# A change to a kernel

A Trainium2 kernel in raw Bass. Each change is traced through the code before it is run; then its result is given, and at the end why.

## The inputs

From the reference program:

~~~python
D_MODEL = 1024
BATCH = 1
SEQ = 256
DEPTH = 2
GRID_W = 64
CTX_LEN = 256
D_MIX = D_MODEL
HEAD_DIM = 64
CONV_CH = D_MIX // 4
CONV_K = 3
ATT_HEADS = D_MIX // 2 // HEAD_DIM
ATT_KV_HEADS = 2
ATT_GROUP = ATT_HEADS // ATT_KV_HEADS
WINDOW = 128
BLOCK = 128
GLA_HEADS = D_MIX // 4 // HEAD_DIM
GLA_DK = HEAD_DIM
GLA_DV = HEAD_DIM
GLA_RANK = 16
GLA_NORMALIZER = 16.0
GLA_CHUNK = 32
D_FF = ((8 * D_MODEL + 3 * 256 - 1) // (3 * 256)) * 256
N_MOD = 6
ROPE_BASE = 10000.0
EPS = 1e-6
COL_SIZES = (CONV_CH, CONV_CH, CONV_CH,
             ATT_HEADS * HEAD_DIM, ATT_KV_HEADS * HEAD_DIM, ATT_KV_HEADS * HEAD_DIM,
             GLA_HEADS * GLA_DK, GLA_HEADS * GLA_DK, GLA_HEADS * GLA_DV, GLA_HEADS * GLA_DV,
             2 * GLA_RANK)
N_IN = sum(COL_SIZES)
COL_SPLITS = tuple(int(v) for v in np.cumsum(COL_SIZES)[:-1])
N_MEM = 256
MLSTM_HEADS = 4
MLSTM_HEAD_DIM = D_MODEL // 16
MLSTM_WIDTH = MLSTM_HEADS * MLSTM_HEAD_DIM
MLSTM_CHUNK = 64
MLSTM_CONV = 4
def setup_inputs(seed=0):
    out = dict(first_inputs(seed))
    for name, value in second_inputs(seed + 1).items():
        if name != "x":
            out[name + "_2"] = value
    return out
def setup_inputs(seed=0):
    import zlib
    import numpy as np
    out = dict(_drawn_inputs(seed))
    spreads = {}
    factors = {'attn_sink': 3.886,
     'gla_norm_g': 3.989,
     'mlstm_b_i_2': 51.435,
     'conf_ln_b_2': 3.094,
     'norm_xattn_w_2': 3.54,
     'norm_final_w_2': 8.481,
     'mlstm_norm_w_2': 3.621}
    for name, (base, spread) in spreads.items():
        noise = np.random.default_rng([zlib.crc32(name.encode()), seed]).standard_normal(out[name].shape)
        drawn = base * np.exp(spread * noise) if base else spread * noise
        out[name] = __import__('jax').numpy.asarray(drawn.astype(out[name].dtype))
    for name, factor in factors.items():
        out[name] = (out[name] * factor).astype(out[name].dtype)
    return out
~~~

## The kernel

This version passes the check below. Parts that the changes do not touch are left out, as marked.

~~~python
from contextlib import ExitStack
import numpy as np
import concourse.bass as bass
from concourse import mybir
F32 = mybir.dt.float32
F32R = mybir.dt.float32r
U8 = mybir.dt.uint8
ALU = mybir.AluOpType
ACT = mybir.ActivationFunctionType
AX = mybir.AxisListType
P = 128
D = 1024
KT = D // P
T = 256
TT = T // P
EPS = 1e-6
DEPTH = 2
FF = 2816
FT = FF // P
HD = 64
N_EXP = 8
PIECE = 2048
SLOTS = 6
SPLITS = 3
AHEAD = 2
FFN_PIECES = FT + 2 * FT // 4
MOD_PIECES = 6 * D // 256
EARLY = 8
NEG = -1.0e30
# ... lines 30 to 33 left out
    at, n = {}, 0
    for layer in range(DEPTH):
# ... lines 36 to 38 left out
    for layer in range(DEPTH):
# ... lines 40 to 43 left out
        at[name, 0] = (n, n + width)
# ... lines 45 to 63 left out
    at = [n for n, kind in enumerate(kinds) if kind == "split"]
    return at[s] if s < len(at) else s - len(at) + len(kinds)
def build(nc, A, y_out):
    with ExitStack() as ctx:
        place = {"at": -(-nc.sbuf_base // 32) * 32}
        def sb(name, shape, dt=F32, over=None):
# ... lines 70 to 76 left out
        hT = sb("hT", [P, KT, 2 * T])
        h_lo = sb("h_lo", [P, KT, 2 * T], F32R, over="hT")
        mixT = sb("mixT", [P, KT, 2 * T])
        mix_lo = sb("mix_lo", [P, KT, 2 * T], F32R, over="mixT")
        a_hi = sb("a_hi", [P, KT, 2 * T], F32R)
        Z = sb("Z", [P, FT * 2 * T])
        Zr = sb("Zr", [P, FT * 2 * T], F32R, over="Z")
        tok = sb("tok", [P, 4 * 384])
# ... lines 85 to 96 left out
        sc = sb("sc", [P, 96])
# ... lines 98 to 100 left out
        bank = [psum[:, i, :] for i in range(8)]
        Zt = Z[:, :].rearrange("p (f n) -> p f n", n=2 * T)
        hflat = hT[:, :, :].rearrange("p a b -> p (a b)")
        mixflat = mixT[:, :, :].rearrange("p a b -> p (a b)")
        def const(name, lo=0, hi=None):
            a, b = CONST[name]
            return cst[:, a + lo:(b if hi is None else a + hi)]
        def v(name, layer=0, lo=0, hi=None):
            a, b = VEC[name, layer]
            return vec[:, a + lo:(b if hi is None else a + hi)]
        sems, seen = {}, {}
        def sem(name):
            if name not in sems:
                sems[name] = ctx.enter_context(nc.semaphore(name))
            return sems[name]
        def await_next(e, name, n=1):
            k = seen[e.engine, name] = seen.get((e.engine, name), 0) + n
            e.wait_ge(sem(name), k)
        def base(e, name):
            return seen.get((e.engine, name), 0)
        def advance(e, name, n):
            seen[e.engine, name] = base(e, name) + n
        def link(e, ins):
            name = f"own_{str(e.engine).split('.')[-1]}"
            ins.then_inc(sem(name), 1)
            await_next(e, name)
# ... lines 127 to 162 left out
        def mm(pe, *args, last_of=None, **kw):
            ins = pe.matmul(*args, **kw)
            if last_of:
                ins.then_inc(sem(last_of), 1)
            elif stream["release"]:
                ins.then_inc(sem("piece_used"), 1)
                stream["release"] = False
            return ins
# ... lines 171 to 254 left out
        def act_squares(act, n0, n1):
            for k in range(KT):
                act.activation(hT[:, k, n0:n1], xT[:, k, n0:n1], ACT.Square).then_inc(sem("squared"), 1)
        def act_norm(act, n0, n1, segments, split=True, squares=True):
# ... lines 259 to 263 left out
            act.activation(rs, rs, ACT.Exp, scale=-0.5).then_inc(sem("inverse_rms"), 1)
            for k in range(KT if split else 0):
# ... lines 266 to 271 left out
                act.activation(a_hi[:, k, n0:n1], hT[:, k, n0:n1], ACT.Copy).then_inc(sem("h_rounded"), 1)
# ... lines 273 to 289 left out
        def act_split_mix(act, kts, n):
            for k in range(kts):
                act.activation(a_hi[:, k, 0:n], mixT[:, k, 0:n], ACT.Copy).then_inc(sem("mix_rounded"), 1)
# ... lines 293 to 298 left out
        def hid(f, part, of=None):
            at = f * 2 * T + part * T
            return (Zr if of is None else of)[:, at:at + T]
        def pe_ffn(pe, run, off=0, first=False):
            for f in range(FT):
# ... lines 304 to 306 left out
                for half in range(2):
                    for k in range(KT):
                        if first and f == 0 and half == 0:
                            await_next(pe, "h_split")
                        for i, (wp, ap) in enumerate(THREE):
                            last = k == KT - 1 and i == 2
                            mm(pe, bank[2 * (f % 2) + half][:, 0:T],
                               w[wp][:, k * 256 + half * P:k * 256 + (half + 1) * P],
                               h(ap, k, off, off + T), start=k == 0 and i == 0, stop=last,
                               last_of="up" if last and half else None)
                stream["release"] = True
            for q in range(2 * FT):
# ... lines 319 to 323 left out
                for d in range(4):
                    if f == 0 and half == 1:
                        pe.wait_ge(sem("down_added"), run * 8 + d + 1)
                    for i, (wp, ap) in enumerate(THREE):
                        last = f == FT - 1 and i == 2
# ... lines 329 to 332 left out
        def act_ffn(act, run):
            for f in range(FT + 1):
# ... lines 335 to 341 left out
                if f >= 1:
                    act.wait_ge(sem("hidden_full"), run * FT + f)
                    act.activation(hid(f - 1, 0), hid(f - 1, 1, Z), ACT.Copy).then_inc(sem("hidden_rounded"), 1)
            for j in range(FT // 2):
                split_ahead(act, "act")
        def dve_ffn(dve, run, off, gains):
# ... lines 348 to 357 left out
            for j in range(FT // 2):
                split_ahead(dve, "dve")
                if j not in (FT // 4, FT // 2 - 1):
                    continue
                half = int(j > FT // 4)
                for q in range(4 * half, 4 * half + 4):
# ... lines 364 to 485 stand in the diff
        def act_log_sigmoid(act, t):
            await_next(act, "neg_abs")
            link(act, act.activation(t, t, ACT.Exp))
            act.activation(t, t, ACT.Ln, bias=1.0).then_inc(sem("log1p"), 1)
# ... lines 490 to 508 left out
        def pe_mod_piece(pe, m):
# ... lines 510 to 512 left out
            for k in range(KT):
                q = slice(k % 4 * 32, k % 4 * 32 + 32)
                mm(pe, bank[6 + m % 2][q, 0:256], c_mat[:, k, :], w[:, k * 256:(k + 1) * 256], start=k < 4, stop=k >= 4,
                   last_of="mod_sums" if k == KT - 1 else None)
            stream["release"] = True
        def act_mod_rows(act, m, first, rows_at):
            act.wait_ge(sem("mod_sums"), m + 1)
            act.activation(rows_at[:, m - first, :], bank[6 + m % 2][:, 0:256], ACT.Copy).then_inc(sem("mod_rows"), 1)
        def pe_mod_columns(pe, first, n, rows_at):
            pe.wait_ge(sem("mod_rows"), first + n)
            for m in range(first, first + n):
                for j in range(2):
                    mm(pe, bank[7][:, 256 + 4 * m + 2 * j:258 + 4 * m + 2 * j], rows_at[:, m - first, j * P:(j + 1) * P],
                       const("pair"), start=True, stop=True,
                       last_of="mod_columns" if m == first + n - 1 and j == 1 else None)
        def dve_mod_take(dve, first, n):
# ... lines 529 to 534 left out
            for i, name in ((0, "norm1"), (1, "norm2")):
                lo = 8 + 24 * i
# ... lines 537 to 571 left out
        def pe_mod_heads(pe, i):
            if i < len(IN_HEADS[0]):
                pe_mod_piece(pe, IN_HEADS[0][i])
            if i == len(IN_HEADS[0]) + 1:
                pe_mod_columns(pe, EARLY, IN_HEADS[0].stop - EARLY, rows_a)
        def act_mod_heads(act, i):
            if 0 < i <= len(IN_HEADS[0]):
                act_mod_rows(act, IN_HEADS[0][i - 1], EARLY, rows_a)
        def dve_mod_heads(dve, i):
            if i == len(IN_HEADS[0]) + 2:
                await_next(dve, "mod_columns")
                dve_mod_take(dve, EARLY, IN_HEADS[0].stop - EARLY)
# ... lines 584 to 591 left out
        def pe_rope(pe, layer):
            for j in range(5):
                if j >= 4:
                    await_next(pe, "rotated_read")
                mm(pe, bank[j % 4][:, 0:T], const("rot"), Zt[:, 6 + j, 0:T], start=True, stop=True,
                   last_of="rotated")
# ... lines 598 to 605 left out
        def dve_rope_conv(dve, layer):
            for j in range(5):
                await_next(dve, "rotated")
                z, t = Zt[:, 6 + j, 0:T], hT[:, j, 0:T]
                dve.tensor_tensor(t, bank[j % 4][:, 0:T], const("sin"), ALU.mult).then_inc(sem("rotated_read"), 1)
# ... lines 611 to 615 left out
            for c in range(2):
# ... lines 617 to 621 left out
                for j in (1, 2):
                    link(dve, dve.scalar_tensor_tensor(y, U[:, c, 0:ns, j:T + j], w(j), y, ALU.mult, ALU.add))
# ... lines 624 to 650 stand in the diff
        gE = [Z[:, (2 + i) * 1024:(3 + i) * 1024].rearrange("p (c n) -> p c n", c=2) for i in range(2)]
        gA = Z[:, 19 * 512 - 1024:19 * 512 + 1024].rearrange("p (t h n) -> p t h n", t=4, h=4)
        gK = Z[:, 4096:4352].rearrange("p (c n) -> p c n", c=2)
        gKt = Z[:, 4352:4608]
# ... lines 655 to 660 left out
        def pe_gla_gates(pe, layer):
            for t in range(4):
                for d in range(2):
                    ps = bank[t][:, d * 256:(d + 1) * 256]
                    mm(pe, ps, lr_ones[0:17, d, t * P:(t + 1) * P], gate_w[:, layer, d, :], start=True, stop=True,
                       last_of="gates" if d == 1 else None)
            for half in range(2):
                await_next(pe, "log_gates")
                for d in range(2):
                    for c in range(2):
                        for t in (2 * half, 2 * half + 1):
                            mm(pe, bank[4 + 2 * d + c][:, t * P:(t + 1) * P],
                               gG[:, t, d * 256 + c * P:d * 256 + (c + 1) * P],
                               const("tri" if d == 0 else "tri_r"), start=True, stop=True,
                               last_of="decays" if t == 3 else None)
# ... lines 676 to 686 left out
        def dve_gla_gates(dve, layer):
# ... lines 688 to 697 left out
            for g, t_abs in halves:
                await_next(dve, "log1p")
                dve.scalar_tensor_tensor(g, t_abs, -1.0 / 16, g, ALU.mult, ALU.add).then_inc(sem("log_gates"), 1)
# ... lines 701 to 744 left out
        def act_gla_levels(act, layer):
            n = 2 * T if layer == 0 else T
            for i, (l, d) in enumerate(gla_steps()):
                await_next(act, "level_decay")
                e = gE[i % 2][:, :, 0:n]
                act.activation(e, e, ACT.Exp).then_inc(sem("level_exp"), 1)
# ... lines 751 to 905 left out
        def act_gla_norm(act, layer):
# ... lines 907 to 912 left out
            for c in range(2):
                await_next(act, "gla_mean_square")
                link(act, act.activation(gR[:, c, 0:n], bank[4 + c][:, 0:n], ACT.Ln, bias=EPS))
                act.activation(gR[:, c, 0:n], gR[:, c, 0:n], ACT.Exp, scale=-0.5).then_inc(sem("gla_rms"), 1)
            for c in range(2):
                act.activation(gSi[:, c, 0:n], Zt[:, 15 + c, 0:n], ACT.Silu).then_inc(sem("gla_silu"), 1)
# ... lines 919 to 942 left out
        FC = sc[:, 76:84].rearrange("p (t c) -> p t c", t=2)
        BH = Z[:, 18 * 512:18 * 512 + 1536].rearrange("p (h n) -> p h n", h=4)
        FOX_B = [BH, Z[:, 0:1536].rearrange("p (h n) -> p h n", h=4)]
        def mv(t, h):
            return tok[:, t * 768 + h * HD:t * 768 + (h + 1) * HD]
        def fv(t, h):
            return tok[:, t * 768 + 256 + h * HD:t * 768 + 256 + (h + 1) * HD]
        def z2(i):
            return Zt[:, i, 0:T]
# ... lines 952 to 973 left out
        def dve_convs(dve, layer):
            spread = len(B2_WHO) - 4
            def step(g):
# ... lines 977 to 982 left out
                if g == 3:
                    dve.wait_ge(sem("product_out_dve"), base(dve, "product_in_dve"))
# ... lines 985 to 1011 left out
        def pe_b2_gates_ln(pe, layer):
            for c in range(2):
                mm(pe, bank[2][:, 0:T], const("mean"), z2(6 + c), start=c == 0, stop=c == 1,
                   last_of="ln_mean" if c == 1 else None)
# ... lines 1016 to 1019 left out
            for c in range(2):
                await_next(pe, "ln_squared")
                mm(pe, bank[3][:, 0:T], const("mean"), z2(8 + c), start=c == 0, stop=c == 1,
                   last_of="ln_var" if c == 1 else None)
            phase_end(pe)
        def act_b2_gates_ln(act, layer):
            act_log_sigmoid(act, sc[:, 0:24].rearrange("p (t c) -> p t c", t=2))
            for c in range(2):
                await_next(act, "ln_centred")
                act.activation(z2(8 + c), z2(6 + c), ACT.Square).then_inc(sem("ln_squared"), 1)
            await_next(act, "ln_var")
            link(act, act.activation(hT[:, 4, 0:T], bank[3][:, 0:T], ACT.Ln, bias=EPS, scale=4.0))
            act.activation(hT[:, 4, 0:T], hT[:, 4, 0:T], ACT.Exp, scale=-0.5).then_inc(sem("ln_rms"), 1)
# ... lines 1033 to 1039 left out
        def dve_b2_gates_ln(dve, layer):
            bias = v("gate_b", layer).unsqueeze(1).to_broadcast([P, 2, 16])
# ... lines 1042 to 1063 left out
        def dve_decay_columns(dve, B, f0, i0):
            for j in range(4):
# ... lines 1066 to 1069 left out
                if i0 is not None:
                    link(dve, ins)
                    i = [SG[:, t, i0 + j:i0 + j + 1] for t in range(2)]
                    dve.scalar_tensor_tensor(B[:, j, 0:P], const("ident"), i[0], B[:, j, 0:P], ALU.mult, ALU.add)
                    dve.scalar_tensor_tensor(B[:, j, 256:384], const("ident"), i[1], B[:, j, 256:384],
                                             ALU.mult, ALU.add)
        def decay_pairs(B, j, q):
            if q == 0:
                return [(const("tri"), B[:, j, 0:P], P)]
# ... lines 1079 to 1110 stand in the diff
                mm(pe, bank[c][:, 0:T], const("head_mean"), z2(8 + c), start=True, stop=True, last_of="m_mean_square")
            phase_end(pe)
        def act_m_norm(act, layer):
            for c in range(2):
                act.activation(z2(8 + c), z2(6 + c), ACT.Square).then_inc(sem("m_squared"), 1)
                act.activation(z2(4 + c), z2(4 + c), ACT.Sigmoid).then_inc(sem("m_gate"), 1)
            for c in range(2):
                await_next(act, "m_mean_square")
                link(act, act.activation(hT[:, 4 + c, 0:T], bank[c][:, 0:T], ACT.Ln, bias=EPS))
                act.activation(hT[:, 4 + c, 0:T], hT[:, 4 + c, 0:T], ACT.Exp, scale=-0.5).then_inc(sem("m_rms"), 1)
# ... lines 1121 to 1131 left out
        def x_groups(layer):
            g = []
            for j in range(2):
                g += feature_major([z2(2 * j), z2(2 * j + 1)], 0, T, float(P) ** -0.5)
            for j in range(2):
                g += feature_major([z2(4 + 2 * j), z2(5 + 2 * j)], T, 2 * T)
# ... lines 1138 to 1148 stand in the diff
        TOP = sc[:, 48:50].rearrange("p (t e) -> p t e", t=2)
        CMP = mixT[:, 0, 0:128].rearrange("p (t i j) -> p t i j", t=2, i=N_EXP)
        EQ = mixT[:, 1, 0:16].rearrange("p (t e) -> p t e", t=2)
        POS = sc[:, 52:72].rearrange("p (t e) -> p t e", t=2)
# ... lines 1153 to 1203 left out
        def act_router(act):
            await_next(act, "logits_below_max")
            act.activation(EX[:, :, :], EX[:, :, :], ACT.Exp).then_inc(sem("logits_exp"), 1)
            phase_end(act)
        def pe_router(pe):
# ... lines 1209 to 1216 left out
            for b, last in ((1, "tri"), (2, "ones")):
                mm(pe, bank[b][:, 0:N_EXP], const("ones"), RK[:, 0, :], start=True, stop=False)
                mm(pe, bank[b][:, 0:N_EXP], const(last), RK[:, 1, :], start=False, stop=True,
                   last_of="choice_counts" if b == 2 else None)
# ... lines 1221 to 1247 left out
        def act_gather(act, pre, r, i):
# ... lines 1249 to 1252 left out
            act.activation(place_w[i], bank[3][:, 0:T], ACT.Copy).then_inc(sem(pre + "_gates_placed"), 1)
# ... lines 1254 to 1311 left out
        def act_expert(act, pre, r, i, it):
# ... lines 1313 to 1326 left out
            for j in range(PAIRS):
                split_ahead(act, "act", it=it)
                if j == PAIRS // 2 + 1:
                    act.wait_ge(sem(pre + "_down"), r * 2 + 1)
                    act.activation(y_e[:, 0:512], bank[4], ACT.Copy).then_inc(sem(pre + "_y_copied"), 1)
                    act_gather(act, pre, r + 1, 1 - i)
            act.wait_ge(sem(pre + "_down"), r * 2 + 2)
            act.activation(y_e[:, 512:1024], bank[5], ACT.Copy).then_inc(sem(pre + "_y_copied"), 1)
# ... lines 1335 to 1410 left out
        def _(sp):
            sp.dma_start(c_in[:, :], A["c"]).then_inc(sem("c_in"), 16)
            sp.dma_start(cst[:, 0:N_FIRST], A["constants"][:, 0:N_FIRST]).then_inc(sem("consts_in"), 16)
            def load(n, s):
                src = A["stream"][n] if isinstance(n, int) else A["stream"][bass.ds(n, 1)].rearrange("o p c -> (o p) c")
                sp.dma_start(ring[:, s, :], src).then_inc(sem(f"piece_in_{s}"), 16)
            for n in range(2 * SLOTS):
# ... lines 1418 to 1425 left out
                if n == EARLY:
                    sp.dma_start(cst[:, N_FIRST:N_CONST], A["constants"][:, N_FIRST:N_CONST]).then_inc(sem("rest_in"), 16)
                    sp.dma_start(Z[:, 0:2 * LEVELS * P], A["level_masks"]).then_inc(sem("rest_in"), 16)
# ... lines 1429 to 1446 left out
            sp.dma_start(y_out, hT[:, :, 0:T]).then_inc(sem("y_stored"), 16)
            sp.wait_ge(sem("y_stored"), 16)
        @block.tensor
        def _(pe):
            for layer in range(DEPTH):
                n = 2 * T if layer == 0 else T
                if layer == 0:
                    pe_first(pe)
                else:
                    pe_norm(pe, 0, 2 * T)
# ... lines 1457 to 1463 stand in the diff
                pe_gla_out(pe, layer)
                pe_gla_norm(pe, layer)
                pe_products(pe, out_groups(KT, n, gate_gain(layer, 0), 2), "mix_split", "dve")
# ... lines 1467 to 1475 left out
            for layer in range(DEPTH):
                pe_norm(pe, 0, T)
# ... lines 1478 to 1494 stand in the diff
                pe_norm(pe, 0, T)
                if layer == 0:
# ... lines 1497 to 1510 left out
        def _(act):
            for layer in range(DEPTH):
                n = 2 * T if layer == 0 else T
                if layer == 0:
                    act_first(act)
                act_norm(act, 0, 2 * T, b1_segments(layer, 0, 2 * T), squares=layer > 0)
# ... lines 1517 to 1523 stand in the diff
                act_gla_out(act, layer)
                act_gla_norm(act, layer)
# ... lines 1526 to 1536 left out
            for layer in range(DEPTH):
                act_norm(act, 0, T, b2_seg("norm_mix", layer))
                act_outs[layer] = base(act, "product_in_act")
# ... lines 1540 to 1549 stand in the diff
                phase_end(act)
# ... lines 1551 to 1557 stand in the diff
                phase_end(act)
                act_norm(act, 0, T, b2_seg("norm_ffn", layer))
# ... lines 1560 to 1574 left out
        def _(dve):
            for layer in range(DEPTH):
# ... lines 1577 to 1580 left out
                if layer == 0:
                    dve.wait_ge(sem("rest_in"), 48)
                    link(dve, dve.tensor_copy(lvl_mask[:, :, :].rearrange("p l n -> p (l n)"), Z[:, 0:2 * LEVELS * P]))
                dve.memset(lr_ones, 1.0).then_inc(sem("masks_taken"), 1)
# ... lines 1585 to 1591 stand in the diff
                dve_gla_out(dve, layer)
                dve_gla_norm(dve, layer)
# ... lines 1594 to 1604 left out
            for k in range(KT):
                dve.tensor_copy(xT[:, k, 0:T], hT[:, k, 0:T])
            phase_end(dve)
            for layer in range(DEPTH):
                dve_norm(dve, 0, T, b2_seg("norm_mix", layer))
# ... lines 1610 to 1619 stand in the diff
                phase_end(dve)
# ... lines 1621 to 1627 stand in the diff
                phase_end(dve)
                dve_norm(dve, 0, T, b2_seg("norm_ffn", layer))
# ... lines 1630 to 1643 left out
                    phase_end(dve)
            dve_norm(dve, 0, T, [(0, T, (lambda k: v("final2", 0, k, k + 1)), None)], split=False)
# ... lines 1646 to 1651 stand in the diff
EXPERT_PHASES = 41
B1_PHASES = 18
def constants():
# ... lines 1655 to 1673 left out
    after = np.where(r[None, :] >= r[:, None], 0.0, NEG)
# ... lines 1675 to 1693 left out
def by_columns(w, width=256):
    k, n = w.shape
    return w.reshape(k // P, P, n // width, width).transpose(2, 1, 0, 3).reshape(-1, P, PIECE)
# ... lines 1697 to 1708 left out
def rows(x):
    x = np.asarray(x).reshape(1, -1)
    return np.broadcast_to(x, (P, x.shape[1]))
def kernel(**inputs):
# ... lines 1713 to 1715 left out
    pieces = []
    mods = np.concatenate([by_columns(i["w_mod"][l]) for l in range(DEPTH)], 0)
    heads = np.array([64 * h + k for t in range(4) for h in (t, t + 4) for k in range(64)])
    for l in range(DEPTH):
# ... lines 1720 to 1729 stand in the diff
        w = i["w_in_2"][l]
        w = np.concatenate([w[:, 1288:1544], w[:, 1032:1288], w[:, 0:512], w[:, 1024:1032], w[:, 3080:3088],
                            np.zeros((D, 240), np.float32), w[:, 512:1024], w[:, 1544:3080]], 1)
# ... lines 1733 to 1771 left out
    def turned(x):
# ... lines 1773 to 1777 left out
    A = {}
    for name, a in arrays.items():
        A[name] = nc.dram_tensor(f"in_{name}", a.shape, mybir.dt.from_np(a.dtype), kind="ExternalInput").ap()
# ... lines 1781 to 1785 left out
~~~

## The check

Each version is built for the chip and then run in the instruction-level simulator with its race detector on. The run must end, and the outputs must be finite and agree with the reference within bounds. A version can fail by a data race, a semaphore race, a deadlock, NaN or inf, wrong values, a read of memory that it has not written, or a refusal by the build. The simulator fills memory that was never written with NaN and refuses most reads of bytes that still belong to an earlier tile.

## Change 1, to the kernel above

~~~diff
--- before.py
+++ after.py
@@ -364,122 +364,153 @@
                     dve.wait_ge(sem("down"), run * 8 + q + 1)
                     ps, x = bank[4 + q % 4][:, 0:T], xT[:, q, off:off + T]
                     dve.scalar_tensor_tensor(x, ps, gains(q), x, ALU.mult, ALU.add).then_inc(sem("down_added"), 1)
-        BUF, TURN, MIX = 4, 2, 3
-        S = [hT[:, i, 0:512] for i in range(BUF)]
-        PT = [hT[:, BUF + i, 0:512] for i in range(2)]
-        def pe_attention(pe, units, between=lambda i: None):
-            n = len(units)
+        BUF, TURN, MIX = 3, 2, 3
+        def s_buf(pair, i, e):
+            w = pair["nk"] + 2
+            return hflat[:, (2 * (i % BUF) + e) * w:(2 * (i % BUF) + e + 1) * w]
+        def pt_buf(pair, j, e):
+            at = (2 * (j % 2) + e) * 512
+            return Z[:, at:at + 512] if pair["sinks"] else hflat[:, 2048 + at // 2:2304 + at // 2]
+        def cols(i, of):
+            at = (i % BUF) * 12 + 2 * of
+            return sc[:, at:at + 2]
+        MAX, NEG_MAX, DEN, FLOOR, NEG_DEN, INV = range(6)
+        def pe_attention(pe, pairs, between=lambda i: None):
+            n = len(pairs)
             s_rd, p_rdy, pt_cp, o_cp = (base(pe, x) for x in ("scores_read", "probs", "probs_turned", "heads_out"))
             for i in range(n + MIX):
                 if i < n:
-                    u = units[i]
-                    if i >= 2:
-                        pe.wait_ge(sem("scores_read"), s_rd + i - 1)
-                    for j, (l, r, m) in enumerate(u["scores"]):
-                        last = j == len(u["scores"]) - 1
-                        mm(pe, bank[(6 if u["apart"] else 0) + i % 2][:, 0:m], l, r, start=j == 0, stop=last,
-                           last_of="scores" if last and not u["apart"] else None)
-                    if u["apart"]:
-                        l, r = u["apart"]
-                        mm(pe, bank[i % 2][:, 0:u["nk"]], l, r, start=True, stop=True, last_of="scores")
+                    p = pairs[i]
+                    if i >= 1:
+                        pe.wait_ge(sem("scores_read"), s_rd + 2 * i)
+                    for j in range(len(p["scores"][0])):
+                        for e in range(2):
+                            l, r, m = p["scores"][e][j]
+                            last = j == len(p["scores"][0]) - 1
+                            mm(pe, bank[(6 if p["apart"] else 0) + e][:, 0:m], l, r, start=j == 0, stop=last,
+                               last_of="scores" if last and not p["apart"] else None)
+                    for e in range(2 if p["apart"] else 0):
+                        l, r = p["apart"][e]
+                        mm(pe, bank[e][:, 0:p["nk"]], l, r, start=True, stop=True, last_of="scores")
                 if 0 <= i - TURN < n:
-                    u, j = units[i - TURN], i - TURN
-                    pe.wait_ge(sem("probs"), p_rdy + j + 1)
-                    if j >= 2:
-                        pe.wait_ge(sem("probs_turned"), pt_cp + j - 1)
-                    for b in range(u["nk"] // P):
-                        ins = pe.transpose(bank[2 + j % 2][:, b * P:(b + 1) * P],
-                                           S[j % BUF][:, b * P:(b + 1) * P], const("ident"))
-                    ins.then_inc(sem("turned"), 1)
+                    p, j = pairs[i - TURN], i - TURN
+                    if j >= 1:
+                        pe.wait_ge(sem("probs_turned"), pt_cp + 2 * j)
+                    for e in range(2):
+                        pe.wait_ge(sem("probs"), p_rdy + 2 * j + e + 1)
+                        for b in range(p["nk"] // P):
+                            ins = pe.transpose(bank[2 + e][:, b * P:(b + 1) * P],
+                                               s_buf(p, j, e)[:, b * P:(b + 1) * P], const("ident"))
+                        ins.then_inc(sem("turned"), 1)
                 if i >= MIX:
-                    u, j = units[i - MIX], i - MIX
-                    pe.wait_ge(sem("probs_turned"), pt_cp + j + 1)
+                    p, j = pairs[i - MIX], i - MIX
+                    pe.wait_ge(sem("probs_turned"), pt_cp + 2 * j + 2)
                     if j >= 2:
                         pe.wait_ge(sem("heads_out"), o_cp + j - 1)
-                    lo, hi = u["rows"]
-                    for b, vt in enumerate(u["v"]):
-                        last = b == len(u["v"]) - 1
-                        mm(pe, bank[4 + j % 2][lo:hi, 0:P], vt, PT[j % 2][:, b * P:(b + 1) * P],
-                           start=b == 0, stop=last, last_of="mixed" if last else None)
+                    nb = p["nk"] // P
+                    for b in range(nb):
+                        for e in range(2):
+                            rows_, at = p["place"][e]
+                            mm(pe, bank[4 + j % 2][rows_, at], p["v"][e][b], pt_buf(p, j, e)[:, b * P:(b + 1) * P],
+                               start=b == 0, stop=b == nb - 1, last_of="mixed" if b == nb - 1 and e else None)
                 between(i)
-            for x in ("scores_read", "probs", "probs_turned", "heads_out"):
-                advance(pe, x, n)
-        def act_attention(act, units, between=lambda i: None):
-            n = len(units)
-            nm, td, mx = (base(act, x) for x in ("neg_max", "turned", "mixed"))
+            advance(pe, "scores_read", 2 * n)
+            advance(pe, "probs", 2 * n)
+            advance(pe, "probs_turned", 2 * n)
+            advance(pe, "heads_out", n)
+        def act_attention(act, pairs, between=lambda i: None):
+            n = len(pairs)
+            nm, td, mx, sk = (base(act, x) for x in ("neg_max", "turned", "mixed", "sink_put"))
             for i in range(n + MIX):
                 if i < n:
-                    u = units[i]
-                    col = (i % BUF) * 8
+                    p = pairs[i]
                     act.wait_ge(sem("neg_max"), nm + i + 1)
-                    if u["apart"]:
-                        act.activation(sc[:, col + 3:col + 4], sc[:, col + 1:col + 2], ACT.Exp)
-                        act.activation(S[i % BUF][:, 0:u["nk"]], S[i % BUF][:, 0:u["nk"]], ACT.Exp,
-                                       bias=sc[:, col + 1:col + 2]).then_inc(sem("exps"), 1)
-                    else:
-                        if u["sink"] is not None:
-                            act.activation(sc[:, col + 3:col + 4], u["sink"], ACT.Exp, bias=sc[:, col + 1:col + 2])
-                        act.activation(S[i % BUF][:, 0:u["nk"]], S[i % BUF][:, 0:u["nk"]], ACT.Exp,
-                                       bias=sc[:, col + 1:col + 2], accum_out=sc[:, col + 2:col + 3])\
+                    if p["apart"]:
+                        act.activation(cols(i, FLOOR), cols(i, NEG_MAX), ACT.Exp)
+                    for e in range(2):
+                        neg = cols(i, NEG_MAX)[:, e:e + 1]
+                        if p["apart"]:
+                            s = s_buf(p, i, e)[:, 0:p["nk"]]
+                            act.activation(s, s, ACT.Exp, bias=neg).then_inc(sem("exps"), 1)
+                            continue
+                        if p["sinks"]:
+                            act.wait_ge(sem("sink_put"), sk + 2 * i + e + 1)
+                        s = s_buf(p, i, e)[:, 0:p["nk"] + (1 if p["sinks"] else 0)]
+                        act.activation(s, s, ACT.Exp, bias=neg, accum_out=cols(i, DEN)[:, e:e + 1])\
                            .then_inc(sem("exps"), 1)
                 if 0 <= i - TURN < n:
-                    u, j = units[i - TURN], i - TURN
-                    act.wait_ge(sem("turned"), td + j + 1)
+                    p, j = pairs[i - TURN], i - TURN
                     if j >= 2:
                         act.wait_ge(sem("mixed"), mx + j - 1)
-                    act.activation(PT[j % 2][:, 0:u["nk"]], bank[2 + j % 2][:, 0:u["nk"]], ACT.Copy)\
-                       .then_inc(sem("probs_turned"), 1)
+                    for e in range(2):
+                        act.wait_ge(sem("turned"), td + 2 * j + e + 1)
+                        act.activation(pt_buf(p, j, e)[:, 0:p["nk"]], bank[2 + e][:, 0:p["nk"]], ACT.Copy)\
+                           .then_inc(sem("probs_turned"), 1)
                 if i >= MIX:
-                    u, j = units[i - MIX], i - MIX
+                    p, j = pairs[i - MIX], i - MIX
                     act.wait_ge(sem("mixed"), mx + j + 1)
-                    lo, hi = u["rows"]
-                    act.activation(u["out"], bank[4 + j % 2][lo:hi, 0:P], ACT.Copy)\
+                    act.activation(p["out"], bank[4 + j % 2][:, 0:p["out"].shape[-1]], ACT.Copy)\
                        .then_inc(sem("heads_out"), 1)
                 between(i)
-            for x in ("neg_max", "turned", "mixed"):
-                advance(act, x, n)
-        def dve_attention(dve, units, between=lambda i: None):
-            n = len(units)
+            advance(act, "neg_max", n)
+            advance(act, "turned", 2 * n)
+            advance(act, "mixed", n)
+            if pairs[0]["sinks"]:
+                advance(act, "sink_put", 2 * n)
+        def dve_attention(dve, pairs, between=lambda i: None):
+            n = len(pairs)
             so, ex, td = (base(dve, x) for x in ("scores", "exps", "turned"))
             for i in range(n + 1):
                 if i < n:
-                    u = units[i]
-                    col = (i % BUF) * 8
-                    dve.wait_ge(sem("scores"), so + i + 1)
-                    if i >= BUF:
-                        dve.wait_ge(sem("turned"), td + i - BUF + 1)
-                    src = bank[6 + i % 2] if u["apart"] else bank[i % 2]
-                    ins = dve.tensor_tensor_reduce(S[i % BUF][:, 0:u["nk"]], src[:, 0:u["nk"]], u["mask"], 1.0,
-                                                   u["init"], ALU.add, ALU.max, sc[:, col:col + 1])
-                    if u["apart"]:
+                    p = pairs[i]
+                    for e in range(2):
+                        dve.wait_ge(sem("scores"), so + 2 * i + (2 if p["apart"] else e + 1))
+                        if i >= BUF:
+                            dve.wait_ge(sem("turned"), td + 2 * (i - BUF) + e + 1)
+                        src = bank[(6 if p["apart"] else 0) + e][:, 0:p["nk"]]
+                        ins = dve.tensor_tensor_reduce(s_buf(p, i, e)[:, 0:p["nk"]], src, p["mask"], 1.0, p["init"][e],
+                                                       ALU.add, ALU.max, cols(i, MAX)[:, e:e + 1])
+                        if not p["apart"]:
+                            ins.then_inc(sem("scores_read"), 1)
+                    if p["apart"]:
                         link(dve, ins)
                     else:
-                        ins.then_inc(sem("scores_read"), 1)
-                        await_next(dve, "scores_read")
-                    dve.tensor_scalar(sc[:, col + 1:col + 2], sc[:, col:col + 1], -1.0, None, ALU.mult)\
-                       .then_inc(sem("neg_max"), 1)
+                        await_next(dve, "scores_read", 2)
+                    dve.tensor_scalar(cols(i, NEG_MAX), cols(i, MAX), -1.0, None, ALU.mult).then_inc(sem("neg_max"), 1)
                 if i >= 1:
-                    u, j = units[i - 1], i - 1
-                    col = (j % BUF) * 8
-                    den = sc[:, col + 2:col + 3]
-                    Sj = S[j % BUF][:, 0:u["nk"]]
-                    dve.wait_ge(sem("exps"), ex + j + 1)
-                    if u["apart"]:
-                        ins = dve.tensor_tensor_reduce(Sj, bank[j % 2][:, 0:u["nk"]], Sj, HD ** -0.5, 0.0, ALU.mult,
-                                                       ALU.add, den)
-                        ins.then_inc(sem("scores_read"), 1)
-                        await_next(dve, "scores_read")
-                        link(dve, dve.tensor_scalar(sc[:, col + 4:col + 5], den, -1.0, None, ALU.mult))
-                        link(dve, dve.tensor_tensor(den, den, sc[:, col + 4:col + 5], ALU.max))
-                        link(dve, dve.tensor_tensor(den, den, sc[:, col + 3:col + 4], ALU.max))
-                    elif u["sink"] is not None:
-                        link(dve, dve.tensor_tensor(den, den, sc[:, col + 3:col + 4], ALU.add))
-                    link(dve, dve.reciprocal(sc[:, col + 5:col + 6], den))
-                    dve.tensor_scalar(Sj, Sj, sc[:, col + 5:col + 6], None, ALU.mult).then_inc(sem("probs"), 1)
+                    p, j = pairs[i - 1], i - 1
+                    den = cols(j, DEN)
+                    for e in range(2 if p["apart"] else 0):
+                        s = s_buf(p, j, e)[:, 0:p["nk"]]
+                        dve.wait_ge(sem("exps"), ex + 2 * j + e + 1)
+                        dve.tensor_tensor_reduce(s, bank[e][:, 0:p["nk"]], s, HD ** -0.5, 0.0, ALU.mult, ALU.add,
+                                                 den[:, e:e + 1]).then_inc(sem("scores_read"), 1)
+                    if p["apart"]:
+                        await_next(dve, "scores_read", 2)
+                        link(dve, dve.tensor_scalar(cols(j, NEG_DEN), den, -1.0, None, ALU.mult))
+                        link(dve, dve.tensor_tensor(den, den, cols(j, NEG_DEN), ALU.max))
+                        link(dve, dve.tensor_tensor(den, den, cols(j, FLOOR), ALU.max))
+                    dve.wait_ge(sem("exps"), ex + 2 * j + 2)
+                    link(dve, dve.reciprocal(cols(j, INV), den))
+                    for e in range(2):
+                        s = s_buf(p, j, e)[:, 0:p["nk"]]
+                        dve.tensor_scalar(s, s, cols(j, INV)[:, e:e + 1], None, ALU.mult).then_inc(sem("probs"), 1)
                 between(i)
             between(n + 1)
-            for x in ("scores", "exps", "turned"):
-                advance(dve, x, n)
+            advance(dve, "scores", 2 * n)
+            advance(dve, "exps", 2 * n)
+            advance(dve, "turned", 2 * n)
+        def pool_sinks(pool, pairs, after):
+            for other in ("pe", "act", "dve"):
+                pool.wait_ge(sem(f"phase_{other}"), after)
+            td = base(pool, "turned")
+            for i, p in enumerate(pairs):
+                for e in range(2):
+                    if i >= BUF:
+                        pool.wait_ge(sem("turned"), td + 2 * (i - BUF) + e + 1)
+                    pool.tensor_copy(s_buf(p, i, e)[:, p["nk"]:p["nk"] + 1], p["sinks"][e])\
+                        .then_inc(sem("sink_put"), 1)
+            advance(pool, "turned", 2 * len(pairs))
         def dve_log_sigmoid_a(dve, z, t):
             link(dve, dve.tensor_scalar(t, z, -1.0, None, ALU.mult))
             dve.tensor_tensor(t, t, z, ALU.min).then_inc(sem("neg_abs"), 1)
@@ -624,27 +655,26 @@
                 link(dve, dve.tensor_tensor(mixT[:, c, 0:ns * T].rearrange("p (s n) -> p s n", s=ns), y, seg(2),
                                             ALU.mult))
             phase_end(dve)
-        def b1_units(layer):
-            units = []
+        HALVES = (slice(0, HD), slice(HD, P))
+        def b1_pairs(layer):
+            pairs = []
             for s in range(2 if layer == 0 else 1):
-                for h in range(8):
-                    g, t = divmod(h, 4)
-                    r0 = g * HD
+                for t in range(4):
                     for q in range(TT):
-                        tq = s * T + q * P
+                        at = slice(s * T + q * P, s * T + (q + 1) * P)
                         keys = (0, 2 * T) if s == 0 else (T, 2 * T)
                         nk = keys[1] - keys[0]
                         if s == 0:
                             mask = const("masks", 0, 512) if q == 1 else const("masks", 384, 896)
                         else:
                             mask = const("masks", 128, 384)
-                        units.append(dict(apart=None,
-                            scores=[(Zt[r0:r0 + HD, 6 + t, tq:tq + P], Zt[r0:r0 + HD, 10, keys[0]:keys[1]], nk)],
-                            nk=nk, mask=mask, init=v("sink", layer, h, h + 1), sink=v("sink", layer, h, h + 1),
-                            v=[tok[:, b * 384 + g * HD:b * 384 + (g + 1) * HD] for b in range(keys[0] // P, keys[1] // P)],
-                            rows=((h % 2) * HD, (h % 2 + 1) * HD),
-                            out=mixT[(h % 2) * HD:(h % 2 + 1) * HD, 2 + h // 2, tq:tq + P]))
-            return units
+                        sinks = [v("sink", layer, h, h + 1) for h in (t, t + 4)]
+                        pairs.append(dict(apart=None, nk=nk, mask=mask, init=sinks, sinks=sinks,
+                            scores=[[(Zt[r, 6 + t, at], Zt[r, 10, keys[0]:keys[1]], nk)] for r in HALVES],
+                            v=[[tok[:, b * 384 + g * HD:b * 384 + (g + 1) * HD] for b in range(keys[0] // P, keys[1] // P)]
+                               for g in range(2)],
+                            place=[(r, slice(0, P)) for r in HALVES], out=mixT[:, 2 + t, at]))
+            return pairs
         gB = [hflat[:, d * 1024:(d + 1) * 1024].rearrange("p (c n) -> p c n", c=2) for d in range(2)]
         gG = hflat[:, 2048:4096].rearrange("p (t c) -> p t c", t=4)
         gM = [Z[:, i * 1024:(i + 1) * 1024].rearrange("p (c n) -> p c n", c=2) for i in range(2)]
@@ -1079,32 +1109,28 @@
             return [(const("tri"), B[:, j, P:384], 256), (const("ones"), B[:, j, 0:P], P)]
         def causal(q):
             return const("masks", 512, 640) if q == 0 else const("masks", 384, 640)
-        def fox_units():
-            units = []
-            for h in range(8):
-                part, j = divmod(h, 4)
-                r = slice((h % 2) * HD, (h % 2 + 1) * HD)
+        def fox_pairs():
+            pairs = []
+            for c in range(4):
                 for q in range(TT):
-                    nk = (q + 1) * P
-                    units.append(dict(apart=None,
-                        scores=[(Zt[r, 10 + h // 2, q * P:(q + 1) * P], Zt[r, 14 + h // 2, 0:nk], nk)]
-                               + decay_pairs(FOX_B[part], j, q),
-                        nk=nk, mask=causal(q), init=3 * NEG, sink=None,
-                        v=[fv(t, h) for t in range(q + 1)], rows=(r.start, r.stop),
-                        out=mixT[r, 4 + h // 2, q * P:(q + 1) * P]))
-            return units
-        def mlstm_units():
-            units = []
-            for h in range(4):
-                r = slice((h % 2) * HD, (h % 2 + 1) * HD)
+                    nk, at = (q + 1) * P, slice(q * P, (q + 1) * P)
+                    pairs.append(dict(apart=None, nk=nk, mask=causal(q), init=[3 * NEG] * 2, sinks=None,
+                        scores=[[(Zt[r, 10 + c, at], Zt[r, 14 + c, 0:nk], nk)]
+                                + decay_pairs(FOX_B[c // 2], 2 * (c % 2) + e, q) for e, r in enumerate(HALVES)],
+                        v=[[fv(t, 2 * c + e) for t in range(q + 1)] for e in range(2)],
+                        place=[(r, slice(0, P)) for r in HALVES], out=mixT[:, 4 + c, at]))
+            return pairs
+        def mlstm_pairs():
+            pairs = []
+            for c in range(2):
                 for q in range(TT):
-                    nk = (q + 1) * P
-                    units.append(dict(
-                        apart=(Zt[r, h // 2, q * P:(q + 1) * P], Zt[r, 2 + h // 2, 0:nk]),
-                        scores=decay_pairs(BH, h, q), nk=nk, mask=causal(q), init=FC[:, q, h:h + 1], sink=None,
-                        v=[mv(t, h) for t in range(q + 1)], rows=(r.start, r.stop),
-                        out=Zt[r, 6 + h // 2, q * P:(q + 1) * P]))
-            return units
+                    nk, at = (q + 1) * P, slice(q * P, (q + 1) * P)
+                    pairs.append(dict(nk=nk, mask=causal(q), init=[FC[:, q, 2 * c + e:2 * c + e + 1] for e in range(2)],
+                        sinks=None, apart=[(Zt[r, c, at], Zt[r, 2 + c, 0:nk]) for r in HALVES],
+                        scores=[decay_pairs(BH, 2 * c + e, q) for e in range(2)],
+                        v=[[mv(t, 2 * c + e) for t in range(q + 1)] for e in range(2)],
+                        place=[(r, slice(0, P)) for r in HALVES], out=Zt[:, 6 + c, at]))
+            return pairs
         def pe_m_norm(pe, layer):
             for c in range(2):
                 await_next(pe, "m_squared")
@@ -1138,11 +1164,12 @@
             for j in range(2):
                 g += token_major([tok[:, t * 768 + 256 * j:t * 768 + 256 * (j + 1)] for t in range(2)], 2)
             return g
-        def x_units():
-            return [dict(apart=None, scores=[(Zt[:, h, q * P:(q + 1) * P], z2(4 + h), T)], nk=T,
-                         mask=const("masks", 128, 384), init=3 * NEG, sink=None,
-                         v=[tok[:, t * 768 + h * P:t * 768 + (h + 1) * P] for t in range(2)], rows=(0, P),
-                         out=mixT[:, h, q * P:(q + 1) * P]) for h in range(4) for q in range(TT)]
+        def x_pairs():
+            return [dict(apart=None, nk=T, mask=const("masks", 128, 384), init=[3 * NEG] * 2, sinks=None,
+                         scores=[[(Zt[:, h, q * P:(q + 1) * P], z2(4 + h), T)] for q in range(TT)],
+                         v=[[tok[:, t * 768 + h * P:t * 768 + (h + 1) * P] for t in range(2)]] * 2,
+                         place=[(slice(0, P), slice(q * P, (q + 1) * P)) for q in range(TT)],
+                         out=mixT[:, h, 0:T]) for h in range(4)]
         LG = sc[:, 0:16].rearrange("p (t e) -> p t e", t=2)
         RK = sc[:, 16:32].rearrange("p (t e) -> p t e", t=2)
         EX = sc[:, 32:48].rearrange("p (t e) -> p t e", t=2)
@@ -1457,7 +1484,7 @@
                 pe_products(pe, b1_groups(layer), "h_split")
                 phase_end(pe)
                 pe_rope(pe, layer)
-                pe_attention(pe, b1_units(layer), (lambda i: pe_mod_heads(pe, i)) if layer == 0 else lambda i: None)
+                pe_attention(pe, b1_pairs(layer), (lambda i: pe_mod_heads(pe, i)) if layer == 0 else lambda i: None)
                 phase_end(pe)
                 pe_gla_gates(pe, layer)
                 pe_gla_levels(pe, layer)
@@ -1478,17 +1505,17 @@
                 pe_products(pe, b2_groups(layer), "h_split", B2_WHO)
                 phase_end(pe)
                 pe_b2_gates_ln(pe, layer)
-                pe_attention(pe, mlstm_units())
+                pe_attention(pe, mlstm_pairs())
                 phase_end(pe)
                 pe_m_norm(pe, layer)
-                pe_attention(pe, fox_units())
+                pe_attention(pe, fox_pairs())
                 phase_end(pe)
                 pe_products(pe, out_groups(KT, T, one, 2), "mix_split", "dve")
                 phase_end(pe)
                 pe_norm(pe, 0, 2 * T)
                 pe_products(pe, x_groups(layer), "h_split")
                 phase_end(pe)
-                pe_attention(pe, x_units())
+                pe_attention(pe, x_pairs())
                 phase_end(pe)
                 pe_products(pe, out_groups(4, T, one, 4), "mix_split", "dve")
                 phase_end(pe)
@@ -1517,7 +1544,7 @@
                 take_products(act, "act", b1_groups(layer), upto=FIRST_SPLITS[layer])
                 phase_end(act)
                 act_rope(act, layer)
-                act_attention(act, b1_units(layer), (lambda i: act_mod_heads(act, i)) if layer == 0 else lambda i: None)
+                act_attention(act, b1_pairs(layer), (lambda i: act_mod_heads(act, i)) if layer == 0 else lambda i: None)
                 phase_end(act)
                 act_gla_gates(act, layer)
                 act_gla_levels(act, layer)
@@ -1540,10 +1567,10 @@
                 take_products(act, "act", b2_groups(layer), B2_WHO)
                 phase_end(act)
                 act_b2_gates_ln(act, layer)
-                act_attention(act, mlstm_units())
+                act_attention(act, mlstm_pairs())
                 phase_end(act)
                 act_m_norm(act, layer)
-                act_attention(act, fox_units())
+                act_attention(act, fox_pairs())
                 phase_end(act)
                 act_split_mix(act, KT, T)
                 take_products(act, "act", out_groups(KT, T, one, 2), "dve")
@@ -1551,7 +1578,7 @@
                 act_norm(act, 0, 2 * T, mem_seg(layer))
                 take_products(act, "act", x_groups(layer))
                 phase_end(act)
-                act_attention(act, x_units())
+                act_attention(act, x_pairs())
                 phase_end(act)
                 act_split_mix(act, 4, T)
                 take_products(act, "act", out_groups(4, T, one, 4), "dve")
@@ -1585,7 +1612,7 @@
                 take_products(dve, "dve", b1_groups(layer), upto=FIRST_SPLITS[layer])
                 phase_end(dve)
                 dve_rope_conv(dve, layer)
-                dve_attention(dve, b1_units(layer), (lambda i: dve_mod_heads(dve, i)) if layer == 0 else lambda i: None)
+                dve_attention(dve, b1_pairs(layer), (lambda i: dve_mod_heads(dve, i)) if layer == 0 else lambda i: None)
                 phase_end(dve)
                 dve_gla_gates(dve, layer)
                 dve_gla_levels(dve, layer)
@@ -1610,10 +1637,10 @@
                 take_products(dve, "dve", b2_groups(layer), B2_WHO, dve_convs(dve, layer))
                 phase_end(dve)
                 dve_b2_gates_ln(dve, layer)
-                dve_attention(dve, mlstm_units())
+                dve_attention(dve, mlstm_pairs())
                 phase_end(dve)
                 dve_m_norm(dve, layer)
-                dve_attention(dve, fox_units())
+                dve_attention(dve, fox_pairs())
                 phase_end(dve)
                 dve_split_mix(dve, KT, T)
                 take_products(dve, "dve", out_groups(KT, T, one, 2), "dve")
@@ -1621,7 +1648,7 @@
                 dve_norm(dve, 0, 2 * T, mem_seg(layer))
                 take_products(dve, "dve", x_groups(layer))
                 phase_end(dve)
-                dve_attention(dve, x_units())
+                dve_attention(dve, x_pairs())
                 phase_end(dve)
                 dve_split_mix(dve, 4, T)
                 take_products(dve, "dve", out_groups(4, T, one, 4), "dve")
@@ -1646,6 +1673,8 @@
             dve.drain().then_inc(sem("y_ready"), 1)
         @block.gpsimd
         def _(pool):
+            for layer in range(DEPTH):
+                pool_sinks(pool, b1_pairs(layer), layer * B1_PHASES // DEPTH + 2)
             for other in ("pe", "act", "dve"):
                 pool.wait_ge(sem(f"phase_{other}"), B1_PHASES)
             pool.dma_start(xT[:, :, T:2 * T], A["memT"]).then_inc(sem("mem_in"), 16)
@@ -1720,10 +1749,12 @@
         w = i["w_in"][l]
         none = np.zeros((D, 112), np.float32)
         w = np.concatenate([w[:, 0:768], w[:, 768:1280][:, heads], w[:, 1280:2576], none, w[:, 2576:2592], none], 1)
+        out = i["w_out"][l]
+        out = np.concatenate([out[0:256], out[256:768][heads], out[768:]], 0)
         if l == 0:
-            pieces += [mods[0:EARLY], by_columns(w), mods[EARLY:EARLY + MOD_PIECES], by_columns(i["w_out"][l])]
+            pieces += [mods[0:EARLY], by_columns(w), mods[EARLY:EARLY + MOD_PIECES], by_columns(out)]
         else:
-            pieces += [by_columns(w), mods[EARLY + MOD_PIECES:], by_columns(i["w_out"][l])]
+            pieces += [by_columns(w), mods[EARLY + MOD_PIECES:], by_columns(out)]
         for _ in range(2 if l == 0 else 1):
             pieces += ffn_pieces(i["w_up"][l][:, 0:FF], i["w_up"][l][:, FF:2 * FF], i["w_down"][l])
     for l in range(DEPTH):
~~~

### Trace

1. The diff, in order.
 - `BUF` goes from 4 to 3. `S` becomes `s_buf(pair, i, e)` in `hflat`, with stride `w = pair["nk"] + 2`. `PT` becomes `pt_buf`, in `Z` for sink pairs and in `hflat` from 2048 otherwise. Statistics move to `cols`, 12 columns of `sc` per slot.
 - `pe_attention`: two halves `e` per pair; scores in banks 0/1 (apart: 6/7 plus 0/1), transposes in 2/3, mixing in 4/5; `scores_read`, `probs`, `probs_turned` count two per pair.
 - `act_attention`: exponent over `nk+1` columns with sinks, after `sink_put`.
 - `dve_attention`: two reductions per pair, then a shared reciprocal.
 - `pool_sinks`: Pool copies sinks to column `nk` of each `s_buf`.
 - `b1_pairs`, `fox_pairs`, `mlstm_pairs`, `x_pairs` replace the unit lists; `x_pairs` places both halves on all partitions and in different columns.
 - The engine programs call the pair lists, Pool runs `pool_sinks` at the start, and `w_out` rows are permuted by `heads`.

2. Head order. `b1_pairs` puts heads t and t+4 on the two halves of `mixT[:, 2 + t, at]`. `heads` is built as `for t in range(4) for h in (t, t + 4)`. `out[256:768][heads]` gives the same order to the `w_out` rows, so this closes.

3. Pool start. For layer 0, `after` is 0*18//2 + 2 = 2; for layer 1 it is 11. Do the first sinks land while `dve_rope_conv` still uses `hT[:, j, 0:T]` (columns 512 to 767 at j=1)? The sink of slot 0, e=0 is at column 512. `phase_end(dve)` closes `dve_rope_conv`, and another follows the products, so count 2 is reached after rope if the norm has no phase end of its own. The `dve_norm` body is left out. `EXPERT_PHASES = 41` leaves 23 phases after B1. The printed second-block calls account for nine per layer without any in the norms, while one in each of three norms per layer would give 24. Count 2 therefore fits the end of rope, and the suspicion closes on that count.

4. Sink counts. Layer 0 has 2*4*2 = 16 pairs, so 32 sinks. ACT waits for `sk + 2 * i + e + 1` and advances by 32. Pool advances `turned` by 32, which is what PE adds with one increment per e. GpSimd may access SBUF, and neither operand of the copy is in PSUM. This closes.

5. Score buffers with constant width, layer 0, s=0, nk=512, w=514. Pair 0 holds columns 0..513 and 514..1027, pair 1 holds 1028..1541 and 1542..2055, pair 2 holds 2056..3083. Pair 3 returns to slot 0, and DVE waits for `turned` >= td + 1 and td + 2, the transposes of pair 0. Pool waits for the same. Pairs 0 to 7 close. Whether the few columns past 3071 touch `rows_a` cannot be told, since its definition is left out.

6. The last s=0 pair and the first s=1 pair. In `b1_pairs`, s=1 has `keys = (T, 2 * T)`, so nk = 256 and w = 258 from pair 8 on. Does the slot modulus still separate live pairs?
 - Pair 7: slot 1, indices 2 and 3, w=514, so e=0 is 1028..1541 and e=1 is 1542..2055.
 - Pair 8: slot 2, indices 4 and 5, w=258, so e=0 is 1032..1289 and e=1 is 1290..1547.
 Both halves of pair 8 lie on pair 7's buffers.

7. Is there any wait that orders the two? DVE trip 7 writes pair 7, increments `neg_max`, then finishes pair 6 after `exps` reaches 2*6+2 = 14. Trip 8 waits for `scores` so+17 and for `turned` td + 2*5 + 1 = 11, that is pair 5's first half, and then writes columns 1032..1287. ACT runs `act.activation(s, s, ACT.Exp, ...)` on 1028..1540 for pair 7 after `neg_max` reaches 8 and both sinks. DVE does not wait for `exps` 15 or 16 until after it has written pair 8.

8. Could PE carry that order? PE trip 8 waits for `scores_read` 16, incremented by DVE's own reductions of pair 7, before the exponent. PE trip 7 turns pair 5 and mixes pair 4. Through `between`, `act_mod_rows` follows the exponent of its own trip; the wait inside `pe_mod_piece` is left out, but a bank parity `6 + m % 2` points to rows of an earlier trip. Nothing printed makes DVE's pair 8 wait for ACT's pair 7. The Trainium skill's architecture page says engines run in parallel and synchronise only through semaphores. DVE's write and ACT's in-place read and write of columns 1032..1287 are thus unordered. Pool has the same fault: pair 8's sink goes to column 1288 after `turned` 11, again inside pair 7's first half. Nothing earlier in layer 0 fails.

9. Fox and mLSTM. nk alternates 128 and 256, so w alternates 130 and 258. Pair 1 e=0 is 516..773 and pair 2 e=0 is 520..649, the same overlap.

10. Handshake of apart pairs. For mLSTM, DVE trip 1 first waits for `scores` so+4, which needs PE's pair 1. PE trip 1 first waits for `scores_read` s_rd+2. With `apart`, those increments come only from the second half of DVE trip 1, after the wait for so+4. Neither side can move, so this is a certain deadlock, but it sits in the second block, long after B1.

11. Mixing in `x_pairs`. nb = 2; order b0e0 start, b0e1 start, b1e0, b1e1, all partitions, one bank, columns 0:128 and 128:256. The Trainium skill's PSUM page says a `first_mm` clears written bits over the whole bank and written quadrants, so b1e0 overwrites rather than adds, and queries 0 to 127 lose the first 128 keys. On a chip, wrong values, later still. For the other pair lists the halves are in different quadrants, so the same order is harmless there.

12. Remaining places. In B1, `pt_buf` takes Z columns 0..2047, below Zt 6 to 10 that hold queries and keys; the convolution that uses the low blocks ends with its phase. Banks 2 and 3 are rewritten only after `probs_turned` 2j, and PT slots only after `mixed` of pair j-2. `cols` rows are reused after `turned` of pair i-3, and DEN is read after both `exps`. These close.

13. Weighing. Three faults stand: unordered access, in B1 at pairs 7 and 8 and again in the lists of step 9, the mLSTM deadlock, and the overwritten partial sum in cross attention. The first is reached in layer 0 of the first block and no wait closes it on any schedule, so the forecast is a data race. A deadlock is the alternative if the race were not reported before the second block.

Verdict before the run: it fails with a data race (chance of passing: 2 in 100).

### Result

The version failed with a data race.

~~~text
RaceCondition: Single-core race (core 0)
WRITE(hT_50) without proper synchronization with prior op WRITE(hT_50) which is DVE instruction #133, but this WRITE is only synchronized with DVE instructions through #131.
Prior Instruction I-24516 : DVE TENSOR_TENSOR_REDUCE_ADD_MAX wait:S[turned]>=9 out=[dt.float32@hT_50_set+1028:[[4096, 128], [1, 512]], dt.float32@sc_70_set+12:[[96, 128], [1, 1]]] in=[dt.float32@psum_set:[[4096, 128], [1, 512]], dt.float32@cst_61_set+1154:[[2562, 128], [1, 512]], dt.float32@vec_62_set+73:[[450, 128], [1, 1]], 1] isa_opcode=174 verify=True op_name=TENSOR_TENSOR_REDUCE_ADD_MAX rd1_en=True subdim=0 shape=CustomDveShape.TTSS imm2=0.0 row=1 perf_max=0 stateful=False 
Current Instruction I-29651 :  PL TensorCopy wait:S[turned]>=11 out=[dt.float32@hT_50_set+1288:[[4096, 128], [1, 1]]] in=[dt.float32@vec_62_set+70:[[450, 128], [1, 1]]]  update:S[sink_put]++1
~~~

## Trying a fix

Steps 6 to 8 found it: Pool's pair-8 sink at 1288 waits `turned>=11` and hits pair 7's DVE write from 1028. The stride must be constant within a list, step 9's lists included. Steps 10 and 11 also need a DVE half reorder and sequential mixing.

~~~diff
--- before.py
+++ after.py
@@ -367,5 +367,5 @@
         BUF, TURN, MIX = 3, 2, 3
         def s_buf(pair, i, e):
-            w = pair["nk"] + 2
+            w = (2 * T if pair["sinks"] else T) + 2
             return hflat[:, (2 * (i % BUF) + e) * w:(2 * (i % BUF) + e + 1) * w]
         def pt_buf(pair, j, e):
@@ -409,6 +409,6 @@
                         pe.wait_ge(sem("heads_out"), o_cp + j - 1)
                     nb = p["nk"] // P
-                    for b in range(nb):
-                        for e in range(2):
+                    for e in range(2):
+                        for b in range(nb):
                             rows_, at = p["place"][e]
                             mm(pe, bank[4 + j % 2][rows_, at], p["v"][e][b], pt_buf(p, j, e)[:, b * P:(b + 1) * P],
@@ -461,6 +461,7 @@
             n = len(pairs)
             so, ex, td = (base(dve, x) for x in ("scores", "exps", "turned"))
-            for i in range(n + 1):
-                if i < n:
+            late = bool(pairs[0]["apart"])
+            for i, finish in [(i, f) for i in range(n + 1) for f in (late, not late)]:
+                if not finish and i < n:
                     p = pairs[i]
                     for e in range(2):
@@ -478,5 +479,5 @@
                         await_next(dve, "scores_read", 2)
                     dve.tensor_scalar(cols(i, NEG_MAX), cols(i, MAX), -1.0, None, ALU.mult).then_inc(sem("neg_max"), 1)
-                if i >= 1:
+                if finish and i >= 1:
                     p, j = pairs[i - 1], i - 1
                     den = cols(j, DEN)
@@ -496,5 +497,6 @@
                         s = s_buf(p, j, e)[:, 0:p["nk"]]
                         dve.tensor_scalar(s, s, cols(j, INV)[:, e:e + 1], None, ALU.mult).then_inc(sem("probs"), 1)
-                between(i)
+                if finish != late:
+                    between(i)
             between(n + 1)
             advance(dve, "scores", 2 * n)
~~~

Slots at stride 514 or 258 never overlap, so `turned` of pair i-3 guards each. Apart pairs now release `scores_read` before the next `scores` wait, and each mixing sum ends before the next start in its bank. Sink slots still end at 3084, and non-sink slots at 1548, below the turned probabilities at 2048. The main risks are the layer-1 phase count 11 and `cols` reaching column 35, where left-out `sc` views may lie. Passing is likelier than not. Chance of passing: 70 in 100.

The patched version passed the check.

The run confirms the patched version under the check, with no race, deadlock or wrong values; it was not run on a chip. The constant stride cures the reported fault. The mLSTM reorder and the swapped mixing loops passed together with it, so no run tested either alone. For apart pairs, the patch gives up reducing pair i while ACT exponentiates pair i-1. The risks named at left-out `sc` views and at phase count 11 did not show.

## Why change 1 failed

The deciding rule, from the Trainium skill's architecture page, is that engines synchronise only through semaphores; a wait on an old slot index need not cover the bytes that a newer pair holds. A chip would be harmed (not run): even in DVE's program order, trip 8 writes pair 8 over 1032..1287 before it scales pair 7 there. The earlier kernel was protected by fixed slots, `S = [hT[:, i, 0:512] for i in range(BUF)]`.

The trace in hindsight. Step 6 decided it, and steps 7 and 8 followed the missing order; step 8 named the reported access. One detail of step 7 is wrong and changes nothing: the exponent of pair 7's first half waits only for its own sink, `sk + 15`, not for both.

Step 3 rested on left-out lines, through a phase count. The message reports Pool's sink for pair 8 and none before it, which supports that closing for layer 0, and the passing run supports it for layer 1. Step 5 left open whether the columns past 3071 touch `rows_a`; the patched slots still reach those columns, and the passing run showed no fault there. Step 8 left the wait inside `pe_mod_piece` unseen, and the message confirms that nothing closes the gap for Pool's copy.

The overlap of step 9 is gone with the constant stride. The deadlock of step 10 and the lost partial sum of step 11 were not reached in the failing run. The patched version removes both by order, but no run showed either one fail.

To carry over. When rotating buffers become slices whose stride depends on the item, compute the byte ranges where the item size changes within one list, since a wait on slot index i - BUF then may no longer cover the previous owner of those bytes.
